# A change to a kernel

A Trainium2 kernel in Tile for eight cores. Each change is traced through the code before it is run; then its result is given, and at the end why.

## The inputs

From the reference program:

~~~python
D_MODEL = 2048
BATCH = 1
SEQ = 512
DEPTH = 1
CHUNK = 64
HEAD_DIM = 64
EPS = 1e-5
A_Q_HEADS = 16
A_KV_HEADS = 4
A_GROUP = A_Q_HEADS // A_KV_HEADS
A_WINDOW = 128
A_PREV_CHUNKS = A_WINDOW // CHUNK - 1
A_WIDTH = A_Q_HEADS * HEAD_DIM
A_KV_WIDTH = A_KV_HEADS * HEAD_DIM
B_HEADS = 16
B_PREV_CHUNKS = 8
B_REL_CLIP = 256
B_WIDTH = B_HEADS * HEAD_DIM
IN_WIDTH = A_WIDTH + 2 * A_KV_WIDTH + 3 * B_WIDTH
D_FF = 4 * D_MODEL
NEG_INF = -1e30
kernel_name = "gated_chunk_hybrid_swa_relbias_encoder"
_drawn_inputs = setup_float32
def setup_float32(seed: int = 0) -> dict:
    key = jax.random.key(0)
    ks = jax.random.split(key, 16)
    f32 = jnp.float32
    def w(k, shape, fan_in):
        return jax.random.normal(k, shape, f32) * (fan_in ** -0.5)
    return {
        "x": jax.random.normal(ks[0], (BATCH, SEQ, D_MODEL), f32),
        "norm_mix_g": 1.0 + 0.05 * jax.random.normal(ks[1], (DEPTH, D_MODEL), f32),
        "w_in": w(ks[2], (DEPTH, D_MODEL, IN_WIDTH), D_MODEL),
        "a_sinks": 0.5 * jax.random.normal(ks[3], (DEPTH, A_KV_HEADS, A_GROUP), f32),
        "b_rel_bias": 0.1 * jax.random.normal(ks[4], (DEPTH, B_HEADS, 2 * B_REL_CLIP + 1), f32),
        "w_branch_a": w(ks[5], (DEPTH, A_WIDTH, D_MODEL), A_WIDTH),
        "w_branch_b": w(ks[6], (DEPTH, B_WIDTH, D_MODEL), B_WIDTH),
        "w_gate": w(ks[7], (DEPTH, D_MODEL, 2 * D_MODEL), D_MODEL),
        "w_out": w(ks[8], (DEPTH, D_MODEL, D_MODEL), D_MODEL),
        "norm_mlp_g": 1.0 + 0.05 * jax.random.normal(ks[9], (DEPTH, D_MODEL), f32),
        "w_mlp_in": w(ks[10], (DEPTH, D_MODEL, D_FF), D_MODEL),
        "w_mlp_out": w(ks[11], (DEPTH, D_FF, D_MODEL), D_FF),
        "norm_final_g": 1.0 + 0.05 * jax.random.normal(ks[12], (D_MODEL,), f32),
    }
def setup_float32(seed=0):
    import zlib
    import numpy as np
    out = dict(_drawn_inputs(seed))
    spreads = {}
    factors = {'norm_mix_g': 4.055, 'a_sinks': 52.776, 'b_rel_bias': 8.0, 'norm_mlp_g': 2.921}
    for name, (base, spread) in spreads.items():
        noise = np.random.default_rng([zlib.crc32(name.encode()), seed]).standard_normal(out[name].shape)
        drawn = base * np.exp(spread * noise) if base else spread * noise
        out[name] = __import__('jax').numpy.asarray(drawn.astype(out[name].dtype))
    for name, factor in factors.items():
        out[name] = (out[name] * factor).astype(out[name].dtype)
    return out
def setup_inputs():
    return {k: jnp.asarray(v).astype(jnp.bfloat16) for k, v in setup_float32(0).items()}
~~~

## The kernel

This version passes the check below.

~~~python
import numpy as np
import concourse.bass as bass
import concourse.tile as tile
from concourse import mybir
from concourse.libnrt import PhysicalAddress, get_dma_mask_from_physical, logical_to_physical_core_id
dt = mybir.dt
BF, F32 = dt.bfloat16, dt.float32
AF = mybir.ActivationFunctionType
OP = mybir.AluOpType
AX = mybir.AxisListType
ALL = ("core_a", "core_b", "hbm")
NEG = -1.0e30
EPS = 1e-5
def input_shard_spec():
    return {
        "x": (None, ALL, None),
        "b_rel_bias": (None, ALL, None),
        "w_branch_a": (None, None, ALL),
        "w_branch_b": (None, None, ALL),
        "w_out": (None, None, ALL),
        "norm_mlp_g": (None, ALL),
        "w_mlp_in": (None, None, ALL),
        "w_mlp_out": (None, ALL, None),
    }
def _consts():
    import ml_dtypes
    p = np.arange(128)[:, None]
    q = np.arange(128)[None, :]
    j = np.arange(256)[None, :]
    ident = (p == q).astype(np.float32)
    grp = (p // 8 == q // 8).astype(np.float32)
    dist = np.abs(127 - p - j + 128).astype(np.float32)
    lo = np.where(p >= 64, 64, 128)
    mask = np.where((j >= lo) & (j < lo + 128), 0.0, NEG).astype(np.float32)
    strip = np.zeros((128, 135), np.float32)
    strip[:, 7:135:8] = (p % 16 == np.arange(16)[None, :])
    c = np.concatenate([ident, grp, dist, mask, strip], axis=1)
    slopes = (2.0 ** (-8.0 * np.arange(1, 17) / 16)).astype(np.float32)
    return c.astype(ml_dtypes.bfloat16), -slopes.reshape(1, 16)
def kernel(tc, ins, outs):
    nc = tc.nc
    out = outs[0]
    G = [list(range(8))]
    cnp, snp = _consts()
    c_dram = nc.inline_tensor(cnp, name="kconsts")
    s_dram = nc.inline_tensor(snp, name="kslopes")
    rext_d = nc.dram_tensor("rext_scratch", [2, 640], BF)
    x = ins["x"][0]
    w_in = ins["w_in"][0]
    w_gate = ins["w_gate"][0]
    from contextlib import ExitStack
    with ExitStack() as es:
        wp = es.enter_context(tc.sbuf_pool(name="wp", bufs=1))
        cp = es.enter_context(tc.sbuf_pool(name="cp", bufs=1))
        ap_ = es.enter_context(tc.sbuf_pool(name="actp", bufs=1))
        ps = es.enter_context(tc.psum_pool(name="ps", bufs=1))
        early = ExitStack()
        ep = early.enter_context(tc.sbuf_pool(name="ep", bufs=1))
        PE, SP, POOL = mybir.EngineType.PE, mybir.EngineType.SP, mybir.EngineType.Pool
        ACT, DVE = mybir.EngineType.Activation, mybir.EngineType.DVE
        es.enter_context(tc.manual_schedule(engines={PE, SP, POOL, ACT, DVE}))
        def acc(shape, dtype=F32):
            return ps.tile(shape, dtype, name="bank", tag="bank", bufs=8)
        SYNC = mybir.DependencyInfo(mybir.DependencyClass.Sync, mybir.DependencyReason.DATA)
        paced = []
        def paced_load(dst, src, lag=3):
            d = nc.sync.dma_start(out=dst, in_=src)
            if len(paced) >= lag:
                tc.add_manual_dep(d.ins, paced[-lag].ins.name, SYNC, reason="pace")
            paced.append(d)
        xown = ep.tile([64, 2048], BF, name="xown")
        cst = cp.tile([128, 903], BF, name="cst")
        nc.sync.dma_start(out=xown[:], in_=x[:, :])
        nc.scalar.dma_start(out=cst[:, 0:256], in_=c_dram[:, 0:256])
        pid = nc.sync.partition_id()
        pe_pid = nc.tensor.partition_id()
        ident = cst[:, 0:128]
        grow = cp.tile([18, 128], BF, name="grow")
        nc.gpsimd.dma_start(out=grow[0:16], in_=ins["norm_mix_g"].rearrange("o (k p) -> (o k) p", p=128))
        nc.gpsimd.dma_start(out=grow[16:18], in_=ins["norm_mlp_g"].rearrange("o (k p) -> (o k) p", p=128))
        kvo = (pid // 2) * 64
        col = [(0, kvo + 1024, 64), (64, kvo + 1280, 64), (128, pid * 128, 128), (256, pid * 128 + 2560, 128),
               (384, pid * 128 + 1536, 128), (512, pid * 128 + 3584, 128)]
        wv = w_in.rearrange("(s j p) c -> j p s c", s=4, j=4, p=128)
        win = [ep.tile([128, 4, 640], BF, name=f"win{j}") for j in range(4)]
        tab = ep.tile([2, 513], BF, name="tab")
        win_d = [[] for _ in range(4)]
        def load_win(j, after=None):
            for (d0, s0, n) in col:
                d = nc.sync.dma_start(out=win[j][:, :, d0:d0 + n], in_=wv[j][:, :, bass.ds(s0, n)])
                if after is not None:
                    tc.add_manual_dep(d.ins, after, SYNC, reason="pace")
                win_d[j].append(d.ins.name)
        load_win(0)
        warm = ep.tile([128, 512], BF, name="warm")
        nc.vector.memset(warm[:], 0.0)
        tiny = cp.tile([128, 1], F32, name="tiny")
        nc.vector.memset(tiny[:], 1.0)
        epst = cp.tile([128, 1], F32, name="epst")
        nc.vector.memset(epst[:], EPS)
        ones = ep.tile([128, 128], F32, name="ones")
        nc.vector.memset(ones[:], 1.0)
        nc.scalar.activation(tiny[:], tiny[:], AF.Sqrt)
        wps = acc([128, 512])
        for _ in range(5):
            nc.tensor.matmul(wps[:], lhsT=warm[:, 0:128], rhs=warm[:], start=True, stop=True)
        ss2 = cp.tile([64, 2], F32, name="ss2")
        junk = win[3][0:64].rearrange("p k c -> p (k c)")
        nc.scalar.activation(junk[:, 0:1024], xown[:, 0:1024], AF.Square, accum_out=ss2[:, 0:1])
        nc.vector.tensor_tensor_reduce(out=junk[:, 1024:2048], in0=xown[:, 1024:2048], in1=xown[:, 1024:2048], scale=1.0, scalar=0.0,
                                       op0=OP.mult, op1=OP.add, accum_out=ss2[:, 1:2])
        gps = acc([128, 18], BF)
        nc.tensor.transpose(gps[:], grow[:], ident[0:18, 0:18])
        xrp = acc([128, 16, 64], BF)
        for b in range(16):
            nc.tensor.transpose(xrp[:, b, :], xown[:, 128 * b:128 * b + 128], ident[0:64, 0:64])
        rs = cp.tile([64, 1], F32, name="rs")
        nc.vector.tensor_tensor(rs[:], ss2[:, 0:1], ss2[:, 1:2], op=OP.add)
        nc.scalar.activation(rs[:], rs[:], AF.Sqrt, scale=1.0 / 2048, bias=epst[0:64, 0:1])
        gT = cp.tile([128, 4, 4], F32, name="gT")
        nc.vector.tensor_copy(gT[:], gps[:, 0:16].rearrange("p (s j) -> p j s", j=4))
        xrv = xrp[:].rearrange("p (s j) t -> p j s t", j=4)
        xg = ep.tile([128, 4, 4, 64], F32, name="xg")
        def scale_g(j, a=0, b=4):
            nc.vector.tensor_tensor(xg[:, j, a:b], xrv[:, j, a:b], gT[:, j, a:b].unsqueeze(2).to_broadcast([128, b - a, 64]), op=OP.mult)
        nc.vector.reciprocal(rs[:], rs[:])
        mk = ep.tile([64, 64], F32, name="mk")
        nc.vector.tensor_scalar_mul(mk[:], ident[0:64, 0:64], rs[:, 0:1])
        scale_g(0, 0, 2)
        sps = acc([128, 64])
        nc.tensor.matmul(sps[:], lhsT=ones[0:64, :], rhs=mk[:], start=True, stop=True)
        for _ in range(4):
            nc.tensor.matmul(wps[:], lhsT=warm[:, 0:128], rhs=warm[:], start=True, stop=True)
        rt = ep.tile([128, 64], F32, name="rt")
        xnT = [ap_.tile([128, 8, 4, 64], BF, name=f"xnT{j}", tag="ag", bufs=8) for j in range(1, 4)]
        xn0 = ap_.tile([128, 2, 8, 2, 64], BF, name="xnT0", tag="ag", bufs=8)
        pieces = [(xn0[:, 0], 0, 0, 2), (xn0[:, 1], 0, 2, 4)] + [(xnT[j][:], j + 1, 0, 4) for j in range(3)]
        xrs = ep.tile([128, 16, 64], BF, name="xrs")
        with tc.collective(replica_groups=G, shared_outs=[t for t, _, _, _ in pieces], sems=5) as cc:
            for n, (dst, j, a, b) in enumerate(pieces):
                if n in (1, 2):
                    scale_g(j, a, b)
                o = ep.tile([128, b - a, 64], BF, name=f"xo{n}")
                eng, rr = (nc.vector, sps) if j < 2 else (nc.gpsimd, rt)
                d = eng.tensor_tensor(o[:], xg[:, j, a:b], rr[:].unsqueeze(1).to_broadcast([128, b - a, 64]), op=OP.mult)
                if j >= 2:
                    tc.add_manual_dep(d.ins, win_d[j - 1][3], SYNC, reason="pace")
                if n == 0:
                    gate_i = d.ins.name
                inc = cc.remote_dma_broadcast_einops(dst, o[:], remote_sem=cc.sems[n], repeat="R p k t -> S p R k t")
                cc.wait_inc(cc.sems[n], inc, acquire=[dst])
                if n == 2:
                    nc.scalar.copy(rt[:], sps[:])
                    nc.scalar.copy(xrs[:], xrp[:])
                    nc.scalar.activation(tiny[:], tiny[:], AF.Exp)
                    scale_g(2)
                    scale_g(3)
                    load_win(1, gate_i)
                    nc.sync.dma_start(out=tab[:], in_=ins["b_rel_bias"][0])
                    load_win(2)
        def xnp(j, k, r=slice(0, 8)):
            return xn0[:, k // 2, r, k % 2, :] if j == 0 else xnT[j - 1][:, r, k, :]
        load_win(3)
        nc.sync.dma_start(out=cst[:, 256:903], in_=c_dram[:, 256:903])
        gm = cp.tile([128, 2], F32, name="gm")
        nc.vector.tensor_copy(gm[:], gps[:, 16:18])
        gmh = cp.tile([128, 2], F32, name="gmh")
        nc.vector.tensor_scalar_mul(gmh[:], gm[:], 0.5)
        grpm = cp.tile([128, 128], F32, name="grpm")
        nc.vector.tensor_copy(grpm[:], cst[:, 128:256])
        slope = cp.tile([128, 2], F32, name="slope")
        nc.sync.dma_start(out=slope[:], in_=s_dram[:, bass.ds(pid * 2, 2)].to_broadcast([128, 2]))
        sink_b = cp.tile([128, 2], BF, name="sink_b")
        nc.sync.dma_start(out=sink_b[:], in_=ins["a_sinks"].rearrange("o a b -> o (a b)")[:, bass.ds(pid * 2, 2)].to_broadcast([128, 2]))
        wg = wp.tile([128, 16, 2, 256], BF, name="wg")
        for ab in range(2):
            for hf in range(4):
                paced_load(wg[:, 4 * hf:4 * hf + 4, ab, :],
                           w_gate[512 * hf:512 * hf + 512, bass.ds(pid * 256 + 2048 * ab, 256)].rearrange("(k p) c -> p k c", p=128), 3)
        wbr = wp.tile([128, 2, 8, 256], BF, name="wbr")
        for ab, wb_ in enumerate((ins["w_branch_a"], ins["w_branch_b"])):
            for hf in range(2):
                paced_load(wbr[:, ab, 4 * hf:4 * hf + 4], wb_[0, 512 * hf:512 * hf + 512].rearrange("(k p) c -> p k c", p=128))
        wo = wp.tile([128, 16, 256], BF, name="wo")
        for hf in range(4):
            paced_load(wo[:, 4 * hf:4 * hf + 4], ins["w_out"][0, 512 * hf:512 * hf + 512].rearrange("(k p) c -> p k c", p=128))
        gf = cp.tile([128, 256], BF, name="gf")
        wmi = wp.tile([128, 16, 1024], BF, name="wmi")
        for kk in range(16):
            paced_load(wmi[:, kk], ins["w_mlp_in"][0, 128 * kk:128 * kk + 128])
        wmo = wp.tile([128, 8, 2048], BF, name="wmo")
        def load_wmo(a, b, lag, after=None):
            for kk in range(a, b):
                paced_load(wmo[:, kk], ins["w_mlp_out"][0, 128 * kk:128 * kk + 128], lag)
                if after is not None:
                    tc.add_manual_dep(paced[-1].ins, after, SYNC, reason="pace")
        def xn(k):
            return xnp(k % 4, k // 4)
        rext = ep.tile([2, 640], BF, name="rext")
        nc.vector.tensor_copy(rext[:, 0:256], tab[:, 512:513].to_broadcast([2, 256]))
        nc.vector.tensor_copy(rext[:, 256:640], tab[:, 511:127:-1])
        nc.scalar.dma_start(out=rext_d[:, :], in_=rext[:])
        eb = cp.tile([128, 2, 512], BF, name="eb")
        for h in range(2):
            nc.scalar.dma_start(out=eb[:, h, :], in_=bass.AP(rext_d, 640 * h, [[1, 128], [1, 512]]))
        nc.gpsimd.memset(eb[64:128, :, 448:512], NEG)
        ea = cp.tile([128, 2, 256], F32, name="ea")
        for h in range(2):
            nc.vector.scalar_tensor_tensor(out=ea[:, h, :], in0=cst[:, 256:512], scalar=slope[:, h:h + 1], in1=cst[:, 512:768],
                                           op0=OP.mult, op1=OP.add)
        sink = cp.tile([128, 2], F32, name="sink")
        nc.vector.tensor_copy(sink[:], sink_b[:])
        qa = cp.tile([128, 2, 512], BF, name="qa")
        qb = cp.tile([128, 2, 512], BF, name="qb")
        ka = cp.tile([128, 512], BF, name="ka")
        kb = cp.tile([128, 2, 512], BF, name="kb")
        vaT = cp.tile([128, 512], BF, name="vaT")
        vbT = cp.tile([128, 512], BF, name="vbT")
        half = bass.ds((pe_pid % 2) * 4, 4)
        kvs = cp.tile([128, 2, 256], BF, name="kvs")
        accs = [acc([128, 256])] + [acc([128, 512]) for _ in range(4)]
        for j in range(4):
            wj = win[j]
            for kk in ((0, 2), (2, 4)) if j == 0 else ((0, 4),):
                for m in range(5):
                    for k in range(*kk):
                        nc.tensor.matmul(accs[m][:], lhsT=wj[:, k, 128 * m:128 * m + 128],
                                         rhs=xnp(j, k, half) if m == 0 else xnp(j, k), start=(j == 0 and k == 0), stop=(j == 3 and k == 3))
        pkv, pqa, pkb, pqb, pvb = accs
        def dup(dst, src):
            nc.scalar.mul(dst[0:64].rearrange("p (t q) -> p t q", q=128)[:, :, ::-1], src.rearrange("p (t q) -> p t q", q=128), 0.125)
            nc.vector.tensor_copy(dst[64:128], dst[0:64])
        def split(dst, src):
            nc.scalar.copy(dst[0:64], src)
            nc.vector.tensor_tensor(dst[64:128], src, dst[0:64], op=OP.subtract)
        with tc.collective(replica_groups=G, shared_outs=[ka[:], vaT[:]], sems=1, stream="kv") as cc:
            split(kvs[:, 0, :], pkv[0:64, :])
            nc.vector.tensor_copy(kvs[64:128, 1, :], pkv[64:128, :])
            for arm in tc.SwitchCoreId([POOL], n=128):
                me, base = arm.logical % 8, arm.logical - arm.logical % 8
                own = logical_to_physical_core_id(base + me, arm.node_id_4, trn_type="TRN2")
                cols = slice(256 * (me % 2), 256 * (me % 2) + 256)
                inc = 0
                for (o, i) in ((ka[:, cols], kvs[:, 0, :]), (vaT[64:128, cols], kvs[64:128, 1, :])):
                    for r in (me ^ 1, me):
                        dst = logical_to_physical_core_id(base + r, arm.node_id_4, trn_type="TRN2")
                        pa = PhysicalAddress.from_phys(dst, node_id=arm.node_id_4)
                        cc.remote_dma(o, i, remote_sem=cc.sems[0], pid=pa.pnc, routing_id=pa.rid,
                                      dma_engine_mask=get_dma_mask_from_physical(own, dst))
                        inc += bin(get_dma_mask_from_physical(dst, own)).count("1")
                cc.wait_inc(cc.sems[0], inc, acquire=[ka[:], vaT[:]])
        for h in range(2):
            dup(qa[:, h, :], pqa[64 * h:64 * h + 64, :])
        for h in range(2):
            split(kb[:, h, :], pkb[64 * h:64 * h + 64, :])
        for h in range(2):
            dup(qb[:, h, :], pqb[64 * h:64 * h + 64, :])
        nc.vector.tensor_copy(vbT[:], pvb[:])
        va = cp.tile([128, 4, 64], BF, name="va")
        vb = cp.tile([128, 4, 128], BF, name="vb")
        vaTs, vbTs = vaT, vbT
        def v_transposes():
            tva = acc([128, 4, 64], BF)
            for t in range(4):
                nc.tensor.transpose(tva[:, t, :], vaTs[64:128, 128 * t:128 * t + 128], cst[64:128, 64:128])
            nc.vector.tensor_copy(va[:], tva[:])
            tvb = acc([128, 4, 128], BF)
            for t in range(4):
                nc.tensor.transpose(tvb[:, t, :], vbTs[:, 128 * t:128 * t + 128], ident)
            nc.scalar.copy(vb[:], tvb[:])
        xT = cp.tile([128, 2, 512], BF, name="xT")
        xTv = xT[:].rearrange("p m (r t) -> p m r t", r=8)
        with tc.collective(replica_groups=G, shared_outs=[xT[:]], sems=1) as cc:
            inc = cc.remote_dma_broadcast_einops(xTv, xrs[:], remote_sem=cc.sems[0],
                                                 rearrange="R p (S m) t -> S p m R t")
            cc.wait_inc(cc.sems[0], inc, acquire=[xT[:]])
        xTg = cp.tile([128, 2, 512], F32, name="xTg")
        for m in range(2):
            nc.gpsimd.tensor_scalar_mul(xTg[:, m, :], xT[:, m, :], gm[:, m:m + 1])
        gate = ap_.tile([128, 2, 2, 512], BF, name="gate")
        def gate_steps():
            for m in range(2):
                for ab in range(2):
                    pg = acc([128, 512])
                    for k in range(16):
                        nc.tensor.matmul(pg[:], lhsT=wg[:, k, ab, 128 * m:128 * m + 128], rhs=xn(k), start=(k == 0), stop=(k == 15))
                        if k == 15:
                            nc.scalar.activation(gate[:, ab, m, :], pg[:], AF.Tanh, scale=0.5)
                        yield
        gs = gate_steps()
        def gates(n):
            for _ in range(n):
                next(gs, None)
        gates(9)
        early.close()
        att_stack = ExitStack()
        sp = att_stack.enter_context(tc.sbuf_pool(name="sp", bufs=2, reuse_waits="tile"))
        st = {}
        def score(t, i):
            if i == 0:
                st[t] = dict(mx=sp.tile([128, 4], F32, name="mx", bufs=4), sc=[], pT={})
            tok = slice(128 * t, 128 * t + 128)
            wa = 128 if t == 0 else 256
            w = wa if i < 2 else 128 * (t + 1)
            k0 = 128 * (t + 1) - wa
            mx = st[t]["mx"]
            h = i % 2
            q, e, ew = (qa, ea, 256) if i < 2 else (qb, eb, 512)
            rhs = ka[:, k0:k0 + w] if i < 2 else kb[:, h, 0:w]
            s_ps = acc([128, 512])
            nc.tensor.matmul(s_ps[:, 0:w], lhsT=q[:, h, tok], rhs=rhs, start=True, stop=True)
            s_sb = sp.tile([128, 512], F32, name="ssb", bufs=6)
            nc.vector.tensor_tensor_reduce(out=s_sb[:, 0:w], in0=s_ps[:, 0:w], in1=e[:, h, ew - w:ew], scale=1.0,
                                           scalar=sink[:, h:h + 1] if i < 2 else -3.0e38,
                                           op0=OP.add, op1=OP.max, accum_out=mx[:, i:i + 1])
            st[t]["sc"].append((s_sb, w))
        def exps(t):
            mx = st[t]["mx"]
            nm = sp.tile([128, 4], F32, name="nm", bufs=4)
            nc.vector.tensor_scalar_mul(nm[:], mx[:], -1.0)
            ds = sp.tile([128, 2], F32, name="dsink", bufs=4)
            nc.vector.tensor_tensor(ds[:], sink[:], nm[:, 0:2], op=OP.add)
            sm = sp.tile([128, 4], F32, name="sm", bufs=4)
            pbs = []
            for i in range(4):
                s_sb, w = st[t]["sc"][i]
                pb = sp.tile([128, 512], BF, name="pb", bufs=8)
                nc.scalar.activation(pb[:, 0:w], s_sb[:, 0:w], AF.Exp, bias=nm[:, i:i + 1], accum_out=sm[:, i:i + 1])
                pbs.append((pb, w // 128))
            esk = sp.tile([128, 2], F32, name="esk", bufs=4)
            nc.scalar.activation(esk[:], ds[:], AF.Exp)
            st[t].update(pb=pbs, sm=sm, esk=esk)
        def scores(t):
            for i in range(4):
                score(t, i)
            exps(t)
        def ptrans(t, i):
            pb, nb = st[t]["pb"][i]
            pT_ps = acc([128, 4, 128], BF)
            for b in range(nb):
                nc.tensor.transpose(pT_ps[:, b, :], pb[:, 128 * b:128 * b + 128], ident)
            pT = sp.tile([128, 4, 128], BF, name="pT", bufs=6)
            nc.vector.tensor_copy(pT[:, 0:nb, :], pT_ps[:, 0:nb, :])
            st[t]["pT"][i] = pT
            if i == 1:
                sm = st[t]["sm"]
                nc.vector.tensor_tensor(sm[:, 0:2], sm[:, 0:2], st[t]["esk"][:], op=OP.add)
            if i == 2:
                rinv = sp.tile([128, 4], F32, name="rinv", bufs=4)
                nc.vector.reciprocal(rinv[:], st[t]["sm"][:])
                st[t]["rinv"] = rinv
        def pv(t, i):
            if i == 0:
                st[t]["o"] = acc([128, 4, 64])
            o_ps, nb, h = st[t]["o"], st[t]["pb"][i][1], i % 2
            for b in range(nb):
                kt = t + 1 - nb + b
                v = va[:, kt, :] if i < 2 else vb[:, kt, 64 * h:64 * h + 64]
                nc.tensor.matmul(o_ps[:, i, :], lhsT=st[t]["pT"][i][:, b, :], rhs=v, start=(b == 0), stop=(b == nb - 1))
            if i == 3:
                rinv = st[t]["rinv"]
                o_sb = sp.tile([128, 4, 64], BF, name="o_sb")
                nc.vector.tensor_tensor(o_sb[:], o_ps[:], rinv[:].unsqueeze(2).to_broadcast([128, 4, 64]), op=OP.mult)
                st[t]["osb"] = o_sb
        attT = [ap_.tile([128, 8, 2, 128], BF, name=f"attT{t}", tag="ag", bufs=8) for t in range(4)]
        aos = [cp.tile([128, 2, 128], BF, name=f"ao{t}") for t in range(4)]
        def otrans(t):
            tpo = acc([128, 2, 128], BF)
            for b in range(2):
                nc.tensor.transpose(tpo[:, b, :], st[t]["osb"][:, 2 * b:2 * b + 2, :].rearrange("p a d -> p (a d)"), ident)
            nc.vector.tensor_copy(aos[t][:, :, ::-1], tpo[:])
        def send(cc, j, dst, src, repeat):
            inc = cc.remote_dma_broadcast_einops(dst, src, remote_sem=cc.sems[j], repeat=repeat)
            cc.wait_inc(cc.sems[j], inc, acquire=[dst])
        AGP = "R p m t -> S p R m t"
        score(0, 0)
        score(0, 1)
        gates(3)
        score(0, 2)
        score(0, 3)
        exps(0)
        gates(1)
        v_transposes()
        scores(1)
        gates(5)
        with tc.collective(replica_groups=G, shared_outs=[a[:] for a in attT], sems=4) as cc:
            for t in range(4):
                for i in range(4):
                    ptrans(t, i)
                    if i > 0:
                        pv(t, i - 1)
                    if t < 2:
                        score(t + 2, i)
                    gates((2, 2, 1, 3)[i])
                pv(t, 3)
                if t < 2:
                    exps(t + 2)
                gates(3)
                otrans(t)
                send(cc, t, attT[t][:], aos[t][:], AGP)
        gates(64)
        att_stack.close()
        sp = es.enter_context(tc.sbuf_pool(name="sp2", bufs=2, reuse_waits="tile"))
        mgT = [ap_.tile([128, 8, 2, 128], BF, name=f"mgT{t}", tag="ag", bufs=8) for t in range(4)]
        with tc.collective(replica_groups=G, shared_outs=[a[:] for a in mgT], sems=4) as cc:
            for t in range(4):
                yp = acc([128, 2, 2, 128])
                for ab in range(2):
                    for m in range(2):
                        for r in range(8):
                            nc.tensor.matmul(yp[:, ab, m, :], lhsT=wbr[:, ab, r, 128 * m:128 * m + 128],
                                             rhs=attT[t][:, r, ab, :], start=(r == 0), stop=(r == 7))
                gy = sp.tile([128, 2, 2, 128], F32, name="gy")
                for ab in range(2):
                    nc.vector.scalar_tensor_tensor(out=gy[:, ab], in0=gate[:, ab, :, 128 * t:128 * t + 128], scalar=1.0,
                                                   in1=yp[:, ab], op0=OP.add, op1=OP.mult)
                mo = cp.tile([128, 2, 128], BF, name=f"mo{t}")
                nc.vector.tensor_tensor(mo[:], gy[:, 0], gy[:, 1], op=OP.add)
                send(cc, t, mgT[t][:], mo[:], AGP)
        hgT = [ap_.tile([128, 8, 2, 128], BF, name=f"hgT{t}", tag="ag", bufs=8) for t in range(4)]
        hsend = cp.tile([128, 4, 256], BF, name="hsend")
        hbs = {}
        def htrans(t):
            tph = acc([128, 2, 128], BF)
            for m in range(2):
                nc.tensor.transpose(tph[:, m, :], hbs[t][:, m, :], ident)
            nc.scalar.copy(hsend[:, t, :].rearrange("p (m c) -> p m c", m=2), tph[:])
        with tc.collective(replica_groups=G, shared_outs=[a[:] for a in hgT], sems=4) as cc:
            for t in range(4):
                tok = slice(128 * t, 128 * t + 128)
                hp = acc([128, 2, 128])
                for m in range(2):
                    for k in range(16):
                        nc.tensor.matmul(hp[:, m, :], lhsT=wo[:, k, 128 * m:128 * m + 128], rhs=mgT[t][:, k // 2, k % 2, :],
                                         start=(k == 0), stop=(k == 15))
                if t > 0:
                    htrans(t - 1)
                ho = cp.tile([128, 2, 128], BF, name=f"ho{t}")
                for m in range(2):
                    nc.vector.scalar_tensor_tensor(out=ho[:, m, :], in0=hp[:, m, :], scalar=gmh[:, m:m + 1], in1=xTg[:, m, tok],
                                                   op0=OP.mult, op1=OP.add)
                hb = sp.tile([128, 2, 128], BF, name="hb")
                hb_last = nc.vector.scalar_tensor_tensor(out=hb[:], in0=hp[:], scalar=0.5, in1=xT[:, :, tok], op0=OP.mult, op1=OP.add)
                hbs[t] = hb
                send(cc, t, hgT[t][:], ho[:], AGP)
        load_wmo(0, 8, 3, hb_last.ins.name)
        nc.sync.dma_start(out=gf[:], in_=ins["norm_final_g"].rearrange("(o f n) -> o f n", f=8, o=1).to_broadcast([16, 8, 256]))
        hown = cp.tile([128, 4, 256], BF, name="hown")
        hss = cp.tile([128, 4], F32, name="hss")
        r2 = cp.tile([128, 4], F32, name="r2")
        vv = cp.tile([128, 4], F32, name="vv")
        hv = cp.tile([128, 2, 256], BF, name="hv")
        epsv = cp.tile([128, 1], F32, name="epsv")
        uTs, parts, reds, fins, fos = {}, {}, {}, {}, {}
        def mlp_in(t):
            uT = sp.tile([128, 8, 128], BF, name="uT")
            for hf in range(2):
                up = acc([128, 4, 128])
                for mm in range(4):
                    m = 4 * hf + mm
                    for k in range(16):
                        nc.tensor.matmul(up[:, mm, :], lhsT=wmi[:, k, 128 * m:128 * m + 128], rhs=hgT[t][:, k // 2, k % 2, :],
                                         start=(k == 0), stop=(k == 15))
                ur = sp.tile([128, 4, 128], F32, name="ur")
                nc.scalar.activation(ur[:], up[:], AF.Relu)
                nc.vector.tensor_tensor(uT[:, 4 * hf:4 * hf + 4, :], ur[:], ur[:], op=OP.mult)
            uTs[t] = uT
        def own_send():
            with tc.collective(replica_groups=G, shared_outs=[hown[:]], sems=1) as cc:
                inc = cc.remote_dma_broadcast_einops(hown[:], hsend[:], remote_sem=cc.sems[0], rearrange="R (S p) t n -> S (p R) t n")
                cc.wait_inc(cc.sems[0], inc, acquire=[hown[:]])
        def own_sq():
            for t in range(4):
                jk = sp.tile([128, 256], BF, name="jk")
                nc.scalar.activation(jk[:], hown[:, t, :], AF.Square, accum_out=hss[:, t:t + 1])
            sq = sp.tile([128, 1], F32, name="sq")
            nc.scalar.activation(sq[:], hss[:, 3:4], AF.Sqrt)
        def own_r2():
            hsp = acc([128, 4])
            nc.tensor.matmul(hsp[:], lhsT=grpm[:], rhs=hss[:], start=True, stop=True)
            nc.vector.tensor_scalar(out=vv[:], in0=hsp[:], scalar1=1.0 / 2048, scalar2=EPS, op0=OP.mult, op1=OP.add)
            nc.vector.reciprocal(r2[:], vv[:])
            nc.vector.tensor_scalar_mul(hv[:, 0, :], hown[:, 3, :], vv[:, 3:4])
            nc.vector.scalar_tensor_tensor(out=hv[:, 1, :], in0=hown[:, 3, :], scalar=vv[:, 3:4], in1=hv[:, 0, :], op0=OP.mult, op1=OP.subtract)
            nc.vector.tensor_scalar(out=epsv[:], in0=vv[:, 3:4], scalar1=vv[:, 3:4], scalar2=EPS, op0=OP.mult, op1=OP.mult)
        def mlp_out(t, mids={}, cc=None, slots=None, fin2=None):
            uT = uTs[t]
            part = sp.tile([128, 2048], BF, name="part")
            parts[t] = part
            for n in range(4):
                c0 = 512 * n
                w = 256 if cc is not None and n == 3 else 512
                for b in range(512 // w):
                    yp = acc([128, w])
                    for k in range(8):
                        if (n, k) in mids and b == 0:
                            mids[n, k]()
                        nc.tensor.matmul(yp[:], lhsT=uT[:, k, :], rhs=wmo[:, k, c0 + w * b:c0 + w * b + w], start=(k == 0), stop=(k == 7))
                    cols = slice(c0 + w * b, c0 + w * b + w)
                    if (n + b) % 2 == 0:
                        nc.scalar.copy(part[:, cols], yp[:])
                    else:
                        nc.vector.tensor_copy(part[:, cols], yp[:])
                    if cc is not None:
                        q = slots[n + b]
                        inc = cc.remote_dma_broadcast_einops(q[:], part[:, cols], remote_sem=cc.sems[n + b],
                                                             rearrange="R (S p) n -> S (R p) n")
                        cc.wait_inc(cc.sems[n + b], inc, acquire=[q[:]])
            if cc is not None:
                fin_out(2, cc, cc.sems[5], fin2)
        def reduce_scatter(t):
            red = sp.tile([128, 256], BF, name="red")
            with tc.collective(replica_groups=G, shared_outs=[red[:]], shared_ins=[parts[t][:]], sems=1, stream="rs") as cc:
                inc = cc.remote_dma_broadcast_einops(red[:], parts[t][:], remote_sem=cc.sems[0],
                                                     reduce="R (S p) (f n) -> S (p f) n", op=OP.add, sizes={"p": 16, "f": 8})
                cc.wait_inc(cc.sems[0], inc, acquire=[red[:]], acquire_for_writing=[parts[t][:]])
            reds[t] = red
        def sum_slots(slots, ns, red):
            for n in ns:
                for i in range(2 if n < 3 else 1):
                    f = 2 * n + i if n < 3 else 3 + n
                    nc.tensor.matmul(red[:], lhsT=cst[:, 775 - f:903 - f], rhs=slots[n][:, 256 * i:256 * i + 256],
                                     start=False, stop=(f == 7))
        def fin_h(t):
            hf_ = sp.tile([128, 256], F32, name="hfin")
            nc.vector.scalar_tensor_tensor(out=hf_[:], in0=reds[t][:], scalar=r2[:, t:t + 1], in1=hown[:, t, :], op0=OP.mult, op1=OP.add)
            jk = sp.tile([128, 256], BF, name="jk")
            fs = sp.tile([128, 1], F32, name="fs")
            nc.vector.tensor_tensor_reduce(out=jk[:], in0=hf_[:], in1=hf_[:], scale=1.0, scalar=0.0, op0=OP.mult, op1=OP.add, accum_out=fs[:])
            fins[t] = (hf_, fs)
        def fin_norm(t):
            hf_, fs = fins[t]
            fp_ = acc([128, 1])
            nc.tensor.matmul(fp_[:], lhsT=grpm[:], rhs=fs[:], start=True, stop=True)
            fr = sp.tile([128, 1], F32, name="fr")
            nc.scalar.activation(fr[:], fp_[:], AF.Sqrt, scale=1.0 / 2048, bias=epst[:, 0:1])
            nc.vector.reciprocal(fr[:], fr[:])
            fo = sp.tile([128, 256], BF, name="fo")
            nc.vector.scalar_tensor_tensor(out=fo[:], in0=hf_[:], scalar=fr[:, 0:1], in1=gf[:], op0=OP.mult, op1=OP.mult)
            fos[t] = fo
        def fin_last():
            jk = sp.tile([128, 256], BF, name="jk")
            fs = sp.tile([128, 1], F32, name="fs")
            nc.scalar.activation(jk[:], red[:], AF.Square, accum_out=fs[:])
            pg = sp.tile([128, 256], F32, name="pg", bufs=1)
            nc.vector.tensor_tensor(pg[:], red[:], gf[:], op=OP.mult)
            fp_ = acc([128, 1])
            nc.tensor.matmul(fp_[:], lhsT=grpm[:], rhs=fs[:], start=True, stop=True)
            fr = sp.tile([128, 1], F32, name="fr")
            nc.scalar.activation(fr[:], fp_[:], AF.Sqrt, scale=1.0 / 2048, bias=epsv[:, 0:1])
            nc.vector.reciprocal(fr[:], fr[:])
            fo = sp.tile([128, 256], BF, name="fo")
            fins[3] = nc.vector.tensor_scalar_mul(fo[:], pg[:], fr[:, 0:1])
            fos[3] = fo
        def fin_tile():
            return sp.tile([128, 8, 256], BF, name="fin")
        def fin_gather(t, cc, sem, fin):
            for arm in tc.SwitchCoreId([POOL], n=128):
                me = arm.logical % 8
                phys = [logical_to_physical_core_id(arm.logical - me + r, arm.node_id_4, trn_type="TRN2") for r in range(8)]
                own, dst = phys[me], phys[0]
                pa = PhysicalAddress.from_phys(dst, node_id=arm.node_id_4)
                cc.remote_dma(fin[:, me, :], fos[t][:], remote_sem=sem, pid=pa.pnc, routing_id=pa.rid,
                              dma_engine_mask=get_dma_mask_from_physical(own, dst))
                if me == 0:
                    cc.wait_inc(sem, sum(bin(get_dma_mask_from_physical(q, dst)).count("1") for q in phys), acquire=[fin[:]])
        def fin_out(t, cc, sem, fin):
            inc = cc.remote_dma_broadcast_einops(fin[:], fos[t][:], remote_sem=sem, repeat="R q n -> S q R n")
            cc.wait_inc(sem, inc, acquire=[fin[:]])
        def fin_store(t, fin):
            return nc.sync.dma_start(out=out[0, 128 * t:128 * t + 128, :].rearrange("(r p) (f n) -> (p f) r n", r=8, f=8), in_=fin[:])
        def fin_send(t):
            fin = fin_tile()
            if t == 3:
                nc.gpsimd.memset(fin[:], 0.0)
            with tc.collective(replica_groups=G, shared_outs=[fin[:]], sems=1, stream="fin") as cc:
                (fin_gather if t == 3 else fin_out)(t, cc, cc.sems[0], fin)
            fin_store(t, fin)
        mlp_in(0)
        htrans(3)
        own_send()
        mlp_in(1)
        own_sq()
        mlp_out(0, {(2, 0): own_r2})
        reduce_scatter(0)
        mlp_in(2)
        fin_h(0)
        mlp_out(1, {(2, 0): lambda: fin_norm(0)})
        fin_send(0)
        reduce_scatter(1)
        mlp_in(3)
        fin_h(1)
        mlp_out(2, {(2, 0): lambda: fin_norm(1)})
        fin_send(1)
        reduce_scatter(2)
        slots = [sp.tile([128, 512 if n < 3 else 256], BF, name=f"slot{n}", bufs=1) for n in range(5)]
        fin2 = fin_tile()
        def mid2():
            fin_h(2)
            fin_norm(2)
        with tc.collective(replica_groups=G, shared_outs=[q[:] for q in slots] + [fin2[:]], sems=6) as cc:
            mlp_out(3, {(3, 4): mid2}, cc, slots, fin2)
        red = acc([128, 256])
        reds[3] = red
        for c in range(2):
            nc.tensor.matmul(red[:], lhsT=ident, rhs=hv[:, c, :], start=(c == 0), stop=False)
        sum_slots(slots, (0, 1, 2, 3), red)
        sum_slots(slots, (4,), red)
        fin_last()
        d = fin_store(2, fin2)
        tc.add_manual_dep(d.ins, fins[3].ins.name, SYNC, reason='order')
        fin_send(3)
~~~

## The check

Each version is built for the chip and then run in the instruction-level simulator with its race detector on. The run must end, and the outputs must be finite and agree with the reference within bounds. A version can fail by a data race, a semaphore race, a deadlock, NaN or inf, wrong values, a read of memory that it has not written, or a refusal by the build. The simulator fills memory that was never written with NaN and refuses most reads of bytes that still belong to an earlier tile. Tile gives a tile its slot at its first write; tiles of one tag take their slots in the order in which the code first writes them, while other ready work may be reordered; a deadlock over slots is found when the kernel is built. The race detector takes semaphore waits and drains, with what follows from them, as order. Queue order serves between TensorE's matmuls and transposes, except in the row-tile case below; on another engine it does not order a compute instruction's write after an earlier compute instruction's read, whatever the distance. It also counts as data races, when nothing orders them, two engines on one PSUM bank and 32-partition quadrant, reads included; two matmuls from different row tiles of one tiling mode into one bank and quadrant; and two Pool instructions in which different Q7 cores both read or both write the same 16 partitions, the cores being counted from each operand's start partition. A wait on an engine's compute instruction covers its earlier compute instructions. Most reads of SBUF or PSUM bytes last written under another tensor's name are refused, padding included.

## Change 1, to the kernel above

~~~diff
--- before.py
+++ after.py
@@ -91,7 +91,12 @@
                 if after is not None:
                     tc.add_manual_dep(d.ins, after, SYNC, reason="pace")
                 win_d[j].append(d.ins.name)
-        load_win(0)
+        wg = wp.tile([128, 4, 4, 2, 256], BF, name="wg")
+        wgv = w_gate.rearrange("(s j p) c -> j p s c", s=4, j=4, p=128)
+        def wg_src(j, ab):
+            return wgv[j][:, :, bass.ds(pid * 256 + 2048 * ab, 256)]
+        for ab in range(2):
+            nc.sync.dma_start(out=wg[:, 0, :, ab, :], in_=wg_src(0, ab))
         warm = ep.tile([128, 512], BF, name="warm")
         nc.vector.memset(warm[:], 0.0)
         tiny = cp.tile([128, 1], F32, name="tiny")
@@ -102,23 +107,31 @@
         nc.vector.memset(ones[:], 1.0)
         nc.scalar.activation(tiny[:], tiny[:], AF.Sqrt)
         wps = acc([128, 512])
-        for _ in range(5):
+        for _ in range(3):
             nc.tensor.matmul(wps[:], lhsT=warm[:, 0:128], rhs=warm[:], start=True, stop=True)
-        ss2 = cp.tile([64, 2], F32, name="ss2")
-        junk = win[3][0:64].rearrange("p k c -> p (k c)")
-        nc.scalar.activation(junk[:, 0:1024], xown[:, 0:1024], AF.Square, accum_out=ss2[:, 0:1])
-        nc.vector.tensor_tensor_reduce(out=junk[:, 1024:2048], in0=xown[:, 1024:2048], in1=xown[:, 1024:2048], scale=1.0, scalar=0.0,
-                                       op0=OP.mult, op1=OP.add, accum_out=ss2[:, 1:2])
-        gps = acc([128, 18], BF)
-        nc.tensor.transpose(gps[:], grow[:], ident[0:18, 0:18])
+        xr0 = acc([128, 274], BF)
+        for b in range(4):
+            nc.tensor.transpose(xr0[:, 64 * b:64 * b + 64], xown[:, 512 * b:512 * b + 128], ident[0:64, 0:64])
+        nc.tensor.transpose(xr0[:, 256:274], grow[:], ident[0:18, 0:18])
         xrp = acc([128, 16, 64], BF)
         for b in range(16):
             nc.tensor.transpose(xrp[:, b, :], xown[:, 128 * b:128 * b + 128], ident[0:64, 0:64])
+        gT18 = cp.tile([128, 18], F32, name="gT18")
+        nc.vector.tensor_copy(gT18[:], xr0[:, 256:274])
+        gT = gT18[:, 0:16].rearrange("p (s j) -> p j s", j=4)
+        gm = gT18[:, 16:18]
+        x0v = xr0[:, 0:256].rearrange("p (s t) -> p s t", s=4)
+        raws = [ep.tile([128, 2, 64], BF, name=f"raw{n}") for n in range(2)]
+        for n in range(2):
+            raw_d = nc.vector.tensor_tensor(raws[n][:], x0v[:, 2 * n:2 * n + 2], gT[:, 0, 2 * n:2 * n + 2].unsqueeze(2).to_broadcast([128, 2, 64]), op=OP.mult)
+        ss2 = cp.tile([64, 2], F32, name="ss2")
+        junk = win[3][0:64].rearrange("p k c -> p (k c)")
+        nc.scalar.activation(junk[:, 0:1536], xown[:, 0:1536], AF.Square, accum_out=ss2[:, 0:1])
+        nc.vector.tensor_tensor_reduce(out=junk[:, 1536:2048], in0=xown[:, 1536:2048], in1=xown[:, 1536:2048], scale=1.0, scalar=0.0,
+                                       op0=OP.mult, op1=OP.add, accum_out=ss2[:, 1:2])
         rs = cp.tile([64, 1], F32, name="rs")
         nc.vector.tensor_tensor(rs[:], ss2[:, 0:1], ss2[:, 1:2], op=OP.add)
         nc.scalar.activation(rs[:], rs[:], AF.Sqrt, scale=1.0 / 2048, bias=epst[0:64, 0:1])
-        gT = cp.tile([128, 4, 4], F32, name="gT")
-        nc.vector.tensor_copy(gT[:], gps[:, 0:16].rearrange("p (s j) -> p j s", j=4))
         xrv = xrp[:].rearrange("p (s j) t -> p j s t", j=4)
         xg = ep.tile([128, 4, 4, 64], F32, name="xg")
         def scale_g(j, a=0, b=4):
@@ -126,35 +139,55 @@
         nc.vector.reciprocal(rs[:], rs[:])
         mk = ep.tile([64, 64], F32, name="mk")
         nc.vector.tensor_scalar_mul(mk[:], ident[0:64, 0:64], rs[:, 0:1])
-        scale_g(0, 0, 2)
+        scale_g(0)
         sps = acc([128, 64])
-        nc.tensor.matmul(sps[:], lhsT=ones[0:64, :], rhs=mk[:], start=True, stop=True)
         for _ in range(4):
             nc.tensor.matmul(wps[:], lhsT=warm[:, 0:128], rhs=warm[:], start=True, stop=True)
+        xraw = ap_.tile([128, 2, 8, 2, 64], BF, name="xraw", tag="ag", bufs=8)
+        rr = ap_.tile([128, 8, 128], F32, name="rr", tag="ag", bufs=8)
         rt = ep.tile([128, 64], F32, name="rt")
         xnT = [ap_.tile([128, 8, 4, 64], BF, name=f"xnT{j}", tag="ag", bufs=8) for j in range(1, 4)]
         xn0 = ap_.tile([128, 2, 8, 2, 64], BF, name="xnT0", tag="ag", bufs=8)
         pieces = [(xn0[:, 0], 0, 0, 2), (xn0[:, 1], 0, 2, 4)] + [(xnT[j][:], j + 1, 0, 4) for j in range(3)]
         xrs = ep.tile([128, 16, 64], BF, name="xrs")
-        with tc.collective(replica_groups=G, shared_outs=[t for t, _, _, _ in pieces], sems=5) as cc:
+        gate = ap_.tile([128, 2, 2, 512], BF, name="gate")
+        with tc.collective(replica_groups=G, shared_outs=[xraw[:, 0], xraw[:, 1], rr[:, :, 0:64]] + [t for t, _, _, _ in pieces], sems=8) as cc:
+            for n in range(2):
+                inc = cc.remote_dma_broadcast_einops(xraw[:, n], raws[n][:], remote_sem=cc.sems[6 + n], repeat="R p k t -> S p R k t")
+                cc.wait_inc(cc.sems[6 + n], inc, acquire=[xraw[:, n]])
+            load_win(0, raw_d.ins.name)
+            gpart = [acc([128, 512]) for _ in range(4)]
+            for n in range(2):
+                for g in range(4):
+                    if n == 0 and g == 2:
+                        nc.tensor.matmul(sps[:], lhsT=ones[0:64, :], rhs=mk[:], start=True, stop=True)
+                    for k in range(2 * n, 2 * n + 2):
+                        nc.tensor.matmul(gpart[g][:], lhsT=wg[:, 0, k, g % 2, 128 * (g // 2):128 * (g // 2) + 128],
+                                         rhs=xraw[:, k // 2, :, k % 2, :], start=(k == 0), stop=(k == 3))
             for n, (dst, j, a, b) in enumerate(pieces):
-                if n in (1, 2):
+                if n == 2:
                     scale_g(j, a, b)
                 o = ep.tile([128, b - a, 64], BF, name=f"xo{n}")
-                eng, rr = (nc.vector, sps) if j < 2 else (nc.gpsimd, rt)
-                d = eng.tensor_tensor(o[:], xg[:, j, a:b], rr[:].unsqueeze(1).to_broadcast([128, b - a, 64]), op=OP.mult)
+                eng, rw = (nc.vector, sps) if j < 2 else (nc.gpsimd, rt)
+                d = eng.tensor_tensor(o[:], xg[:, j, a:b], rw[:].unsqueeze(1).to_broadcast([128, b - a, 64]), op=OP.mult)
                 if j >= 2:
                     tc.add_manual_dep(d.ins, win_d[j - 1][3], SYNC, reason="pace")
                 if n == 0:
                     gate_i = d.ins.name
+                    nc.scalar.copy(rt[:], sps[:])
                 inc = cc.remote_dma_broadcast_einops(dst, o[:], remote_sem=cc.sems[n], repeat="R p k t -> S p R k t")
                 cc.wait_inc(cc.sems[n], inc, acquire=[dst])
+                if n == 1:
+                    inc = cc.remote_dma_broadcast_einops(rr[:, :, 0:64], rt[:], remote_sem=cc.sems[5], repeat="R p t -> S p R t")
+                    cc.wait_inc(cc.sems[5], inc, acquire=[rr[:, :, 0:64]])
                 if n == 2:
-                    nc.scalar.copy(rt[:], sps[:])
                     nc.scalar.copy(xrs[:], xrp[:])
                     nc.scalar.activation(tiny[:], tiny[:], AF.Exp)
                     scale_g(2)
                     scale_g(3)
+                    for g in range(4):
+                        nc.vector.tensor_tensor(gate[:, g % 2, g // 2].rearrange("p (r t) -> p r t", r=8),
+                                                gpart[g][:].rearrange("p (r t) -> p r t", r=8), rr[:, :, 0:64], op=OP.mult)
                     load_win(1, gate_i)
                     nc.sync.dma_start(out=tab[:], in_=ins["b_rel_bias"][0])
                     load_win(2)
@@ -162,8 +195,6 @@
             return xn0[:, k // 2, r, k % 2, :] if j == 0 else xnT[j - 1][:, r, k, :]
         load_win(3)
         nc.sync.dma_start(out=cst[:, 256:903], in_=c_dram[:, 256:903])
-        gm = cp.tile([128, 2], F32, name="gm")
-        nc.vector.tensor_copy(gm[:], gps[:, 16:18])
         gmh = cp.tile([128, 2], F32, name="gmh")
         nc.vector.tensor_scalar_mul(gmh[:], gm[:], 0.5)
         grpm = cp.tile([128, 128], F32, name="grpm")
@@ -172,11 +203,9 @@
         nc.sync.dma_start(out=slope[:], in_=s_dram[:, bass.ds(pid * 2, 2)].to_broadcast([128, 2]))
         sink_b = cp.tile([128, 2], BF, name="sink_b")
         nc.sync.dma_start(out=sink_b[:], in_=ins["a_sinks"].rearrange("o a b -> o (a b)")[:, bass.ds(pid * 2, 2)].to_broadcast([128, 2]))
-        wg = wp.tile([128, 16, 2, 256], BF, name="wg")
-        for ab in range(2):
-            for hf in range(4):
-                paced_load(wg[:, 4 * hf:4 * hf + 4, ab, :],
-                           w_gate[512 * hf:512 * hf + 512, bass.ds(pid * 256 + 2048 * ab, 256)].rearrange("(k p) c -> p k c", p=128), 3)
+        for j in range(1, 4):
+            for ab in range(2):
+                paced_load(wg[:, j, :, ab, :], wg_src(j, ab), 3)
         wbr = wp.tile([128, 2, 8, 256], BF, name="wbr")
         for ab, wb_ in enumerate((ins["w_branch_a"], ins["w_branch_b"])):
             for hf in range(2):
@@ -194,8 +223,6 @@
                 paced_load(wmo[:, kk], ins["w_mlp_out"][0, 128 * kk:128 * kk + 128], lag)
                 if after is not None:
                     tc.add_manual_dep(paced[-1].ins, after, SYNC, reason="pace")
-        def xn(k):
-            return xnp(k % 4, k // 4)
         rext = ep.tile([2, 640], BF, name="rext")
         nc.vector.tensor_copy(rext[:, 0:256], tab[:, 512:513].to_broadcast([2, 256]))
         nc.vector.tensor_copy(rext[:, 256:640], tab[:, 511:127:-1])
@@ -221,11 +248,10 @@
         accs = [acc([128, 256])] + [acc([128, 512]) for _ in range(4)]
         for j in range(4):
             wj = win[j]
-            for kk in ((0, 2), (2, 4)) if j == 0 else ((0, 4),):
-                for m in range(5):
-                    for k in range(*kk):
-                        nc.tensor.matmul(accs[m][:], lhsT=wj[:, k, 128 * m:128 * m + 128],
-                                         rhs=xnp(j, k, half) if m == 0 else xnp(j, k), start=(j == 0 and k == 0), stop=(j == 3 and k == 3))
+            for m in range(5):
+                for k in range(4):
+                    nc.tensor.matmul(accs[m][:], lhsT=wj[:, k, 128 * m:128 * m + 128],
+                                     rhs=xnp(j, k, half) if m == 0 else xnp(j, k), start=(j == 0 and k == 0), stop=(j == 3 and k == 3))
         pkv, pqa, pkb, pqb, pvb = accs
         def dup(dst, src):
             nc.scalar.mul(dst[0:64].rearrange("p (t q) -> p t q", q=128)[:, :, ::-1], src.rearrange("p (t q) -> p t q", q=128), 0.125)
@@ -277,14 +303,15 @@
         xTg = cp.tile([128, 2, 512], F32, name="xTg")
         for m in range(2):
             nc.gpsimd.tensor_scalar_mul(xTg[:, m, :], xT[:, m, :], gm[:, m:m + 1])
-        gate = ap_.tile([128, 2, 2, 512], BF, name="gate")
         def gate_steps():
             for m in range(2):
                 for ab in range(2):
                     pg = acc([128, 512])
-                    for k in range(16):
-                        nc.tensor.matmul(pg[:], lhsT=wg[:, k, ab, 128 * m:128 * m + 128], rhs=xn(k), start=(k == 0), stop=(k == 15))
+                    for k in range(4, 16):
+                        nc.tensor.matmul(pg[:], lhsT=wg[:, k // 4, k % 4, ab, 128 * m:128 * m + 128], rhs=xnp(k // 4, k % 4),
+                                         start=(k == 4), stop=(k == 15))
                         if k == 15:
+                            nc.vector.tensor_tensor(pg[:], pg[:], gate[:, ab, m, :], op=OP.add)
                             nc.scalar.activation(gate[:, ab, m, :], pg[:], AF.Tanh, scale=0.5)
                         yield
         gs = gate_steps()
~~~

### Trace

1. The hunks in order.
 - Hunk 1: `wg` becomes [128, 4, 4, 2, 256]. Its j=0 part loads first, and `load_win(0)` moves later.
 - Hunk 2: 3 warm matmuls. New bank `xr0` holds four x blocks and the transposed gains. New tiles are `gT18` (with views `gT`, `gm`) and `raws`. The square sum splits 1536/512.
 - Hunk 3: new `xraw` and `rr` (tag "ag"). `gate` is made earlier, the collective has 8 semaphores and 8 shared outputs, and four `gpart` banks appear. `rt` is copied at n=0 and broadcast into `rr`. DVE multiplies each `gpart` by `rr` into `gate`.
 - Hunks 4 to 6: the old `gm`, `wg` loads and `xn` go.
 - Hunk 7: the j=0 projection loop is no longer split.
 - Hunk 8: `gate_steps` runs k=4..15, and DVE adds the stored partial before the Tanh.

2. Indices of the early gate part. `xown[:, 512 * b:512 * b + 128]` is 128-row block 4b, which is s=b, j=0 under `(s j p)`. `wg[:, 0, k]` holds block s=k, j=0. `xraw[:, k // 2, :, k % 2, :]` holds s=k in [128, 8, 64]. For n=0 k is 0,1 and for n=1 it is 2,3; `start` is at 0 and `stop` at 3. Later, k=4 gives j=1, s=0 in both `wg[:, k // 4, k % 4, ...]` and `xnp(k // 4, k % 4)`; k=15 gives j=3, s=3. All 16 blocks are used once. `g % 2` is ab and `g // 2` is m in both the weight slice and `gate[:, g % 2, g // 2]`.

3. Values. `raws` carries x·g without the token factor, while `rr[:, r, t]` carries rank r's `sps`, which is the factor for token t on every partition. It depends only on the token, so multiplying the finished sum by it equals normalizing first. The partial is rounded to bf16 in `gate`. A pre-activation of spread about 4 has a partial spread of about 2, so the rounding error is near 0.004 before the half scale and tanh. That is of the size of the bf16 roundings already on the path.

4. `xr0`: are the writes legal transposes? It is 274 bf16, 548 bytes, in one bank. Starts are 0, 128, 256, 384 and 512 bytes; runs are 64 and 18 elements. The Trainium skill's PSUM page says a 2-byte transpose writes pairs as 4-byte words, correct where runs are even and start on a 4-byte boundary. These do. It also says such transposes never accumulate, so clearing bits harms nothing.

5. Do K=64 and K=18 transposes into one bank count as different row tiles? Both start at partition 0. One spans a 64-row tile, the other a 32-row tile inside the same rows. The check names different row tiles of one tiling mode; these are different modes with shared rows, and the columns are disjoint. No printed rule makes that a conflict, though how the detector classes a mixed pair is not printed.

6. Gains. `gT18[:, 0:16]` viewed "p (s j) -> p j s" gives the old `gT` values at step 4. Columns 16:18 come from `grow[16:18]`; `gm` feeds `gmh`, and it feeds the Pool multiply as fp32 [128,1] scalars. `gT18` is written in full by one copy before any reader. The old `gm` copy held `gps` until after the collective; `xr0` is now finished earlier.

7. Banks, eight in tag "bank". First writes run `wps`, `xr0`, `xrp`, then `gpart[0]`, `gpart[1]`, `sps` (at n=0, g=2), `gpart[2]`, `gpart[3]`: eight in all. Then five `accs`. By that point `xr0` was last read by `raws`, `xrp` by `xrs` and `scale_g(3)`, `sps` by piece 2, and the gparts by the DVE multiplies. All those lines precede `accs`, and none depends on an `accs` matmul. No cycle arises there.

8. Does the 12-step generator break banks later? `gates(9)` and `gates(3)` finish the first gate. `gates(1)` opens the second; before it ends at 12 steps come `tva`, `tvb`, four scores, and then attention tiles. Strict rotation by eight would block, since `score(2,0)` is the eighth allocation after that `pg`. The passing version already allocates ten banks (`score(0,0)` to `score(1,3)` with `tva`, `tvb`) during its first 16-step gate, so slots come from the free set. The live set is `pg`, `o`, one `pT_ps` and some scores, whose DVE readers precede in program order. There are 48 steps in total: 18 before the attention loop and up to 44 inside; `next(gs, None)` absorbs the surplus.

9. Slots of "ag". Bytes: `xraw` 2·8·2·64·2 = 4096 and `rr` 8·128·4 = 4096, equal to the others. Six tiles take fresh slots, two `attT` take the remaining two, and the other two `attT` can take those of `xraw` and `rr`, last read by the gpart matmuls and the n=2 multiplies. `mgT` then needs the four xn slots, last read by `gates(64)`, which is before it. `hgT` takes the `attT` slots after the `yp` matmuls. Every required release lies earlier in the program. Columns 64:128 of `rr` are never written; every read is `rr[:, :, 0:64]`, so none is touched.

10. SBUF space. `gT18` is 72 bytes against 64+8 removed. `ep` gains `raws`, 512 bytes: 4096+20480+1026+1024+512+256+4096+256+2048+2048+1280 = 37122, becoming 37634. The later `sp2` pool, over the same region, needs at least 4096+1024+4096+4096+1024+8192+1024+2048+1024+8192+1024+4096 = 39936. The peak stays with `sp2`, which is unchanged.

11. Semaphores. `cc.sems[6]` and `[7]` serve raws, `[5]` serves `rr`, 0..4 the pieces; each is used once with its own `inc`, and 8 are declared. No two increments share one. Whether the builder limits `sems` to fewer than 8 is not printed.

12. Cross-core waits. Raw sends need `raws`, which needs only transposes and gains. PE then waits on `xraw` before the `sps` matmul, and `rt` follows `sps`. Each core sends raw, pieces 0 and 1, then `rr` in that order, and no send waits on something a peer provides later. DVE waits on `rr` only after `scale_g(3)`.

13. `rt` and `sps`. `nc.scalar.copy(rt[:], sps[:])` sits between DVE's piece 0 and piece 1 reads of that bank. Could ACT and DVE read together? It is one tile, and the framework serializes same-bank pairs of two engines within a tensor. Pool reads `rt` from n=3, after the copy.

14. Operands. `tensor_tensor(pg[:], pg[:], gate...)` has one PSUM input, one SBUF input and fp32 PSUM output; the PSUM page allows one PSUM input and 4-byte writes on VectorE. The gpart multiply likewise has one PSUM input. Tanh then overwrites the `gate` slice that DVE read, a tracked dependency. `load_win(0, raw_d.ins.name)` follows its producer; `win_d[1][3]` and `[2][3]` exist by n=3 and n=4. `junk` is covered 0:1536 and 1536:2048, and `win[3]` loads later.

15. Weighing. No fault followed to the end. The riskiest new access is the possible reuse of the `xraw` and `rr` slots by `attT`, closed by `rr`'s last read in the n=2 multiplies, ahead of the attention collective. What stays open is the mixed K=64/K=18 bank and the builder's semaphore supply. The forecast is that the version passes.

Verdict before the run: it passes the check (chance of passing: 77 in 100).

### Result

The version passed the check.

## Why change 1 passed

A near version read memory that it had not written, or went out of bounds:

~~~text
concourse.bass_interp.WorkerFailure: Worker process crashed during simulation: 1 (exit code 1), 2 (exit code 1), 3 (exit code 1), 4 (exit code 1), 5 (exit code 1), 6 (exit code 1), 7 (exit code 1), 8 (exit code 1)
Worker 1 raised RuntimeError: Attempt to read data for sbuf tensor xraw_188 (id: 26) accessed memory that's uninitialized
(The other workers' errors are in this exception's `raised`, and on stderr.)
~~~

From that version to this one:

~~~diff
--- before.py
+++ after.py
@@ -146,12 +146,4 @@
         xraw = ap_.tile([128, 2, 8, 2, 64], BF, name="xraw", tag="ag", bufs=8)
         rr = ap_.tile([128, 8, 128], F32, name="rr", tag="ag", bufs=8)
-        gpart = [acc([128, 512]) for _ in range(4)]
-        for n in range(2):
-            for g in range(4):
-                if n == 0 and g == 2:
-                    nc.tensor.matmul(sps[:], lhsT=ones[0:64, :], rhs=mk[:], start=True, stop=True)
-                for k in range(2 * n, 2 * n + 2):
-                    nc.tensor.matmul(gpart[g][:], lhsT=wg[:, 0, k, g % 2, 128 * (g // 2):128 * (g // 2) + 128],
-                                     rhs=xraw[:, k // 2, :, k % 2, :], start=(k == 0), stop=(k == 3))
         rt = ep.tile([128, 64], F32, name="rt")
         xnT = [ap_.tile([128, 8, 4, 64], BF, name=f"xnT{j}", tag="ag", bufs=8) for j in range(1, 4)]
@@ -165,4 +157,12 @@
                 cc.wait_inc(cc.sems[6 + n], inc, acquire=[xraw[:, n]])
             load_win(0, raw_d.ins.name)
+            gpart = [acc([128, 512]) for _ in range(4)]
+            for n in range(2):
+                for g in range(4):
+                    if n == 0 and g == 2:
+                        nc.tensor.matmul(sps[:], lhsT=ones[0:64, :], rhs=mk[:], start=True, stop=True)
+                    for k in range(2 * n, 2 * n + 2):
+                        nc.tensor.matmul(gpart[g][:], lhsT=wg[:, 0, k, g % 2, 128 * (g // 2):128 * (g // 2) + 128],
+                                         rhs=xraw[:, k // 2, :, k % 2, :], start=(k == 0), stop=(k == 3))
             for n, (dst, j, a, b) in enumerate(pieces):
                 if n == 2:
~~~

The easiest place to break is the gate partial's read of `xraw`. A peer writes those bytes by remote DMA. By default `cc.wait_inc` itself executes nothing; this core's later accesses of the `acquire=` buffers wait for the count. The deciding lines are therefore `cc.wait_inc(cc.sems[6 + n], inc, acquire=[xraw[:, n]])`, traced for both halves, and the `gpart` loop that follows them. Every matmul with `rhs=xraw[:, k // 2, :, k % 2, :]` is then a later read and waits for its half.

The near version has the same matmuls, indices and sends, but traces the `gpart` loop before the collective opens. At that point nothing had written `xraw` and no acquire had been declared, so no wait was attached. Its message, a read of `xraw_188` that is "uninitialized", fits this. It names the tensor but not the instruction; likely it is the first `gpart[0]` matmul, with k=0.

`rr` follows the same rule: its acquire is traced at n=1, and the multiplies that read `rr[:, :, 0:64]` come at n=2. The padding columns 64:128 are never read. No cycle arises, because `raws` needs only transposes and gains, not `sps`.

On a chip. No chip run of this version is shown, and a pass in the simulator leaves that open.

The trace in hindsight. The pass was reached without stating the rule that decides it. Step 12 came nearest, with PE waiting on `xraw`, but never quoted the acquire or its place before the matmuls; step 15 ranked slot reuse first instead.

Step 9 is false in "last read by `gates(64)`". The generator has 4·12 = 48 steps: 18 run before the loop and 11 in each of t=0 and t=1, giving 40. In t=2, 2+2+1+3 reach 48, so `gates(64)` issues nothing. The xnT tiles for j=2 and j=3 are last read there, the one for j=1 in t=1, and `xn0` already in the j=0 projection. The slots are still free before `mgT`.

The pass settles, for build and simulator only, the mixed K=64/K=18 bank (step 5), the absence of a bank deadlock (step 8, whose free-set rule stays an inference) and eight semaphores (step 11).

To carry over. When a matmul consumes a buffer filled by remote DMA, check that it is traced after the `cc.wait_inc` whose `acquire=` names that buffer, since of the buffer's accesses only the later ones wait for the count.
